# A change to a kernel

A Trainium2 kernel in raw Bass for eight cores. Each change is traced through the code before it is run; then its result is given, and at the end why.

## The inputs

From the reference program:

~~~python
D_MODEL = 1024
BATCH = 4
SEQ = 4096
DEPTH = 1
DEC_BATCH = 16
DEC_SEQ = 32
CHUNK = 64
GLA_HEADS = 4
GLA_DK = 128
GLA_DV = 256
GLA_KEY = GLA_HEADS * GLA_DK
GLA_VAL = GLA_HEADS * GLA_DV
GLA_RANK = 16
GLA_TAU = 16.0
CONV_DIM = D_MODEL
CONV_W = 3
D_FF = -(-8 * D_MODEL // (3 * 256)) * 256
N_MOD = 6
EPS = 1e-6
IN_SIZES = (GLA_KEY, GLA_KEY, GLA_VAL, GLA_VAL, GLA_RANK, CONV_DIM, CONV_DIM, CONV_DIM, D_MODEL, D_MODEL)
IN_DIM = sum(IN_SIZES)
def setup_inputs(seed: int = 0) -> dict:
    key = jax.random.key(seed)
    ks = jax.random.split(key, 24)
    f32 = jnp.float32
    D = D_MODEL
    def nrm(k, shape, scale):
        return jax.random.normal(k, shape, f32) * scale
    return {
        'x_prompt': nrm(ks[0], (BATCH, SEQ, D), 1.0),
        'x_sample': nrm(ks[1], (DEC_BATCH, DEC_SEQ, D), 1.0),
        'c_prompt': nrm(ks[2], (BATCH, D), 1.0),
        'c_sample': nrm(ks[3], (DEC_BATCH, D), 1.0),
        'state_gla': nrm(ks[4], (DEPTH, DEC_BATCH, GLA_HEADS, GLA_DK, GLA_DV), 0.5),
        'cache_conv': nrm(ks[5], (DEPTH, DEC_BATCH, CONV_W - 1, CONV_DIM), 1.0),
        'w_mod': nrm(ks[6], (DEPTH, D, N_MOD * D), 0.5 * D ** -0.5),
        'b_mod': nrm(ks[7], (DEPTH, N_MOD * D), 0.02),
        'norm1_g': 1.0 + nrm(ks[8], (DEPTH, D), 0.02),
        'w_in': nrm(ks[9], (DEPTH, D, IN_DIM), D ** -0.5),
        'w_alpha': nrm(ks[10], (DEPTH, GLA_RANK, GLA_KEY), GLA_RANK ** -0.5),
        'b_alpha': nrm(ks[11], (DEPTH, GLA_KEY), 0.02),
        'gla_norm_g': 1.0 + nrm(ks[12], (DEPTH, GLA_DV), 0.02),
        'w_gla_out': nrm(ks[13], (DEPTH, GLA_VAL, D), GLA_VAL ** -0.5),
        'conv_w': nrm(ks[14], (DEPTH, CONV_W, CONV_DIM), CONV_W ** -0.5),
        'conv_b': nrm(ks[15], (DEPTH, CONV_DIM), 0.02),
        'w_conv_out': nrm(ks[16], (DEPTH, CONV_DIM, D), CONV_DIM ** -0.5),
        'w_o': nrm(ks[17], (DEPTH, D, D), D ** -0.5),
        'norm2_g': 1.0 + nrm(ks[18], (DEPTH, D), 0.02),
        'w_ffn_in': nrm(ks[19], (DEPTH, D, 2 * D_FF), D ** -0.5),
        'w_ffn_out': nrm(ks[20], (DEPTH, D_FF, D), D_FF ** -0.5),
        'norm_f_g': 1.0 + nrm(ks[21], (D,), 0.02),
    }
~~~

## The kernel

This version passes the check below. Parts that the changes do not touch are left out, as marked.

~~~python
import itertools
import numpy as np
from contextlib import ExitStack
import concourse.bass as bass
import concourse.mybir as mybir
from concourse.bass_utils import run_bass_kernel_spmd
F32 = mybir.dt.float32
BF16 = mybir.dt.bfloat16
AF = mybir.ActivationFunctionType
ALU = mybir.AluOpType
AX = mybir.AxisListType
D = 1024
KT = 8
IN_DIM = 8208
DFF = 2816
NH = 4
EPS = 1e-6
O_Q, O_K, O_V, O_G, O_A, O_CB, O_CC, O_CH, O_GA, O_GB = 0, 512, 1024, 2048, 3072, 3088, 4112, 5136, 6160, 7184
# ... lines 19 to 21 left out
TP = 2048
TM = 2112
TX = 2114
GRP = [(0, 512), (512, 384), (896, 384), (1280, 384), (1664, 448)]
NG = 5
GTILES = [[0, 1, 2, 3], [4, 5, 6], [7, 8, 9], [10, 11, 12], [13, 14, 15, 16]]
TGRP = [g for g in range(NG) for _ in GTILES[g]]
NPB = 4
# ... lines 30 to 36 left out
class Reg:
    __slots__ = ("name", "lw", "rd", "ov")
    def __init__(self, name):
        self.name = name
        self.lw = None
        self.rd = []
        self.ov = []
# ... lines 44 to 46 left out
class Op:
    __slots__ = ("eng", "fn", "deps", "signal", "count", "dma", "dsem", "dval", "idx", "tag", "pos")
    def __init__(self, eng, fn, dma):
        self.eng = eng
# ... lines 51 to 57 left out
class Prog:
# ... lines 59 to 65 left out
    def op(self, eng, fn, reads=(), writes=(), dma=False, pe_acc=False):
# ... lines 67 to 117 left out
    def emit(self, nc, es, final_wait_eng="sp"):
        sems = {e: es.enter_context(nc.semaphore("s_" + e)) for e in self.ENGS}
        dsems = {e: [es.enter_context(nc.semaphore("d_%s%d" % (e, i))) for i in range(self.NDMA[e])]
# ... lines 121 to 133 left out
        def make(e):
            def body(eng):
                waited = {}
                for o in prog.ops[e]:
                    need = {}
                    for d in o.deps:
                        if d.dma:
                            s, v = d.dsem, d.dval
                        else:
                            s, v = sems[d.eng], d.count
# ... lines 144 to 148 left out
                    for k, (s, v) in need.items():
                        eng.wait_ge(s, v)
# ... lines 151 to 156 left out
                if e == final_wait_eng:
                    for e2 in prog.ENGS:
                        n = prog.ndma[e2]
                        for i in range(min(n, prog.NDMA[e2])):
                            cnt = (n - 1 - i) // prog.NDMA[e2] + 1
                            eng.wait_ge(dsems[e2][i], 16 * cnt)
# ... lines 163 to 165 left out
def build():
    nc = bass.Bass("TRN2", target_bir_lowering=False)
    P = Prog()
# ... lines 169 to 173 left out
    xp = din("xp", (NPB * 512, D))
# ... lines 175 to 200 left out
    with es:
        def sb(name, shape, dt=F32):
            return es.enter_context(nc.sbuf_tensor("sb_" + name, list(shape), dt))
        NW = 13
        wring = sb("wring", (128, NW, 1024), BF16)
        wregs = [Reg("w%d" % i) for i in range(NW)]
        held = set()
        wctr = [0]
        A0 = 0
        C0 = KT * TX * 2
        B0 = 17 * 4096
        D0 = B0 + KT * TM * 2
# ... lines 213 to 216 left out
        def view(off, nbytes, dt=BF16):
            v = arena[:, off // 2:(off + nbytes) // 2]
            return v if dt == BF16 else v.bitcast(F32)
        def mreg(name, ranges, grp_):
            r = Reg(name)
            regions.append((r, ranges, grp_))
            return r
        def fm_regs(name, off, nk, width, cols, grp_):
            return [[mreg("%s_%d_%d" % (name, k, i), [(off + (k * width + c0) * 2, off + (k * width + c0 + n) * 2)], grp_)
                     for i, (c0, n) in enumerate(cols)] for k in range(nk)]
        CH = [(i * 128, 128) for i in range(16)] + [(TP, 64)]
        hT = view(A0, KT * TX * 2).rearrange("p (k t) -> p k t", k=KT)
        r_hT = fm_regs("hT", A0, KT, TX, GRP, "hT")
        r_hTh = mreg("hTh", [(A0 + (k * TX + TM) * 2, A0 + (k * TX + TX) * 2) for k in range(KT)], "hT")
        xres = view(A0, 17 * 4096, F32).rearrange("p (n d) -> p n d", d=D)
        r_xres = [[mreg("xres%d_%d" % (i, hf), [(A0 + i * 4096 + hf * 2048, A0 + i * 4096 + hf * 2048 + 2048)], "xres") for hf in range(2)]
                  for i in range(17)]
        ucbT = view(C0, KT * TM * 2).rearrange("p (k t) -> p k t", k=KT)
        r_ucb = fm_regs("ucb", C0, KT, TM, GRP, "ucb")
        qdT = view(B0, NH * TM * 2).rearrange("p (h t) -> p h t", h=NH)
        r_qd = fm_regs("qd", B0, NH, TM, CH, "qk")
        kdT = view(B0 + NH * TM * 2, NH * TM * 2).rearrange("p (h t) -> p h t", h=NH)
        r_kd = fm_regs("kd", B0 + NH * TM * 2, NH, TM, CH, "qk")
        ogT = view(B0, KT * TM * 2).rearrange("p (k t) -> p k t", k=KT)
        r_og = [mreg("og%d" % i, [(B0 + (k * TM + c0) * 2, B0 + (k * TM + c0 + n) * 2) for k in range(KT)], "og") for i, (c0, n) in enumerate(CH)]
        h2T = view(B0, KT * TM * 2).rearrange("p (k t) -> p k t", k=KT)
        r_h2 = fm_regs("h2", B0, KT, TM, GRP, "h2")
        nfg = view(B0, 4096, F32)
        r_nfg = mreg("nfg", [(B0, B0 + 4096)], "nfg")
        mT = view(D0, KT * TM * 2).rearrange("p (k t) -> p k t", k=KT)
        r_mT = fm_regs("mT", D0, KT, TM, GRP, "mT")
        actT = view(D0, 11 * TM * 2).rearrange("p (k t) -> p k t", k=11)
        r_act = fm_regs("act", D0, 11, TM, GRP, "act")
        def ring(name, off, nbytes, n, grp_, dt=BF16):
            vs, rs = [], []
            for i in range(n):
                vs.append(view(off + i * nbytes, nbytes, dt))
# ... lines 254 to 264 stand in the diff
        r_S32 = [mreg("S32_%d" % h, [(D0 + 34816 + h * 1024, D0 + 34816 + (h + 1) * 1024)], "gla") for h in range(NH)]
        Sbf = view(D0 + 38912, 2048).rearrange("p (h v) -> p h v", h=NH)
        r_Sbf = [mreg("Sbf_%d" % h, [(D0 + 38912 + h * 512, D0 + 38912 + (h + 1) * 512)], "gla") for h in range(NH)]
        kdP, r_kdP = [], []
        for i in range(2):
            o_ = C0 + 22528 + i * 4096
            kdP.append(view(o_, 4096).rearrange("p (h t) -> p h t", h=NH))
# ... lines 272 to 280 stand in the diff
        Gbf, r_Gbf = ring("Gbf", C0 + 22528, 2048, NH, "fin")
        bcM, r_bcM = ring("bcM", D0, TM * 4, 2, "gate", F32)
        aT = view(D0 + 40960, TM * 2)
        r_aT = [mreg("aT%d" % i, [(D0 + 40960 + c0 * 2, D0 + 40960 + (c0 + n) * 2)], "gate") for i, (c0, n) in enumerate([(i * 512, 512) for i in range(4)] + [(TP, 64)])]
        gsg, r_gsg = ring("gsg", D0, 2048, 17, "gsg")
        gB1 = view(D0 + 34816, 8192, F32).rearrange("p (a d) -> p a d", a=2)
        r_gB1 = [mreg("gB1_%d" % i, [(D0 + 34816 + i * 4096, D0 + 34816 + (i + 1) * 4096)], "gB1") for i in range(2)]
        Sbfs = view(C0 + 17408, 4096).rearrange("p (s h v) -> p s h v", s=2, h=NH)
        r_Sbfs = [mreg("Sbfs%d" % s, [(C0 + 17408 + s * 2048, C0 + 17408 + (s + 1) * 2048)], "gla") for s in range(2)]
        s0s, r_s0s = ring("s0s", C0 + 21504, 4096, 2, "gla", F32)
        sTm, r_sTm = ring("sTm", D0 + 40960, 1024, 2, "gla")
        kdtm, r_kdtm = ring("kdtm", D0 + 43008, 1024, 2, "gla")
        ogb, r_ogb = ring("ogb", U0, 2048, 2, "gla")
        vtm, r_vtm = ring("vtm", U0 + 4096, 2048, 2, "gla")
        ojunk = view(U0 + 14336, 2048)
        r_ojunk = [mreg("ojunk%d" % h, [(U0 + 14336 + h * 512, U0 + 14336 + (h + 1) * 512)], "gla") for h in range(NH)]
        grow = view(U0, 8192, F32).rearrange("p (a d) -> p a d", a=2)
        r_grow = [mreg("grow%d" % i, [(U0 + i * 4096, U0 + (i + 1) * 4096)], "grow") for i in range(2)]
        ubr, r_ubr = ring("ubr", U0 + 8192, 2056, 2, "conv", F32)
        NU4 = 2 + GRP[4][1] - 64 + 34 * 2
        ub4 = view(U0 + 12304, NU4 * 4, F32)
        r_ub4 = mreg("ub4", [(U0 + 12304, U0 + 12304 + NU4 * 4)], "conv")
        xin, r_xin = ring("xin", U0, 4096, 4, "xin", F32)
        xin2, r_xin2 = ring("xinB", D0 + 21504, 4096, 4, "xin", F32)
        xin, r_xin = xin + xin2, r_xin + r_xin2
        for s_ in (9, 11, 0):
            xin.append(wring[:, s_:s_ + 2, :].rearrange("p a b -> p (a b)").bitcast(F32))
            r_xin.append(Reg("xinW%d" % s_))
            overlap(r_xin[-1], wregs[s_])
            overlap(r_xin[-1], wregs[s_ + 1])
        xnb_, r_xnb = ring("xnb", U0, 2048, 2, "late")
        tmpA, r_tmpA = ring("tmpA", U0 + 4096, 2048, 2, "late", F32)
        gB2 = view(U0 + 8192, 8192, F32).rearrange("p (a d) -> p a d", a=2)
        r_gB2 = [mreg("gB2_%d" % i, [(U0 + 8192 + i * 4096, U0 + 8192 + (i + 1) * 4096)], "late") for i in range(2)]
        for ia in range(len(regions)):
            ra, rga, ga_ = regions[ia]
            for ib in range(ia + 1, len(regions)):
                rb, rgb, gb_ = regions[ib]
                if ga_ != gb_ and any(l1 < h2 and l2 < h1 for (l1, h1) in rga for (l2, h2) in rgb):
                    overlap(ra, rb)
        wa = sb("wa", (128, KT, 16), BF16); r_wa = Reg("wa")
        walpha = sb("walpha", (16, 512), BF16); r_walpha = Reg("walpha")
        vecs = sb("vecs", (128, NV)); r_vecs = Reg("vecs")
        gn = sb("gn", (128, 256)); r_gn = Reg("gn")
        identf = sb("identf", (128, 128)); r_identf = Reg("identf")
        identb = sb("identb", (128, 128), BF16); r_identb = Reg("identb")
        maskT = sb("maskT", (128, 128)); r_maskT = Reg("maskT")
        maskS = sb("maskS", (64, 64)); r_maskS = Reg("maskS")
        rmask = sb("rmask", (128, 576)); r_rmask = Reg("rmask")
        flag = sb("flag", (128, 1)); r_flag = Reg("flag")
        cTf = sb("cTf", (128, KT, 3)); r_cTf = Reg("cTf")
        cTb = sb("cTb", (128, KT, 3), BF16); r_cTb = Reg("cTb")
        modT = sb("modT", (128, 4, KT, 3)); r_modT = [Reg("modT%d" % i) for i in range(4)]
        consts = sb("consts", (128, 4)); r_consts = Reg("consts")
        onesb = sb("onesb", (128, 1), BF16); r_onesb = Reg("onesb")
# ... lines 336 to 342 stand in the diff
        rstdo = sb("rstdo", (128, 2, 4)); r_rstdo = [Reg("rstdo%d" % i) for i in range(2)]
        prevS = sb("prevS", (128, KT, 4)); r_prevS = Reg("prevS")
        ulastS = sb("ulastS", (128, KT, 4)); r_ulastS = Reg("ulastS")
        ulastP = sb("ulastP", (128, KT, 2)); r_ulastP = Reg("ulastP")
        aTp = sb("aTp", (16, 2, 512), BF16); r_aTp = [Reg("aTp%d" % i) for i in range(2)]
        NT4 = 4
        tmpB = sb("tmpB", (128, NT4, 512)); r_tmpB = [Reg("tmpB%d" % i) for i in range(NT4)]
        psum = es.enter_context(nc.psum_tensor("psum", [128, 8, 512], F32))
        r_ps = [Reg("ps%d" % i) for i in range(8)]
        ps_ctr = [0]
        def newbank():
            i = ps_ctr[0] % 8
            ps_ctr[0] += 1
            return i
        def newpair():
            if ps_ctr[0] % 2:
                ps_ctr[0] += 1
            i = ps_ctr[0] % 8
            ps_ctr[0] += 2
            return i
        def psf(b):
            return psum[:, b, :]
        def psf2(b):
            return psum[:, b:b + 2, :].rearrange("p a b -> p (a b)")
        def psb(b):
            return psum[:, b, :].bitcast(BF16)
        sel = sb("sel", (3, 2, 128)); r_sel = Reg("sel")
        ctr = {}
        def rot(name, n):
            i = ctr.get(name, 0) % n
            ctr[name] = ctr.get(name, 0) + 1
            return i
        def dma(eng, out, in_, reads, writes):
            return P.op(eng, lambda e: e.dma_start(out=out, in_=in_), reads=reads, writes=writes, dma=True)
        def act(out, in_, func, reads, writes, bias=None, scale=None, accum_out=None):
            kw = {}
            if bias is not None:
                kw["bias"] = bias
            if scale is not None:
                kw["scale"] = scale
            if accum_out is not None:
                kw["accum_out"] = accum_out
            return P.op("act", lambda e: e.activation(out=out, in_=in_, func=func, **kw), reads=reads, writes=writes)
        def tt(out, in0, in1, op, reads, writes, eng="dve"):
            return P.op(eng, lambda e: e.tensor_tensor(out=out, in0=in0, in1=in1, op=op), reads=reads, writes=writes)
        def ts(out, in0, s1, s2, op0, op1, reads, writes, eng="dve"):
            if s2 is None:
                return P.op(eng, lambda e: e.tensor_scalar(out=out, in0=in0, scalar1=s1, scalar2=None, op0=op0), reads=reads, writes=writes)
            return P.op(eng, lambda e: e.tensor_scalar(out=out, in0=in0, scalar1=s1, scalar2=s2, op0=op0, op1=op1), reads=reads, writes=writes)
        def stt(out, in0, scalar, in1, op0, op1, reads, writes, eng="dve"):
            return P.op(eng, lambda e: e.scalar_tensor_tensor(out=out, in0=in0, scalar=scalar, in1=in1, op0=op0, op1=op1), reads=reads, writes=writes)
        def cp(out, in_, reads, writes, eng="dve"):
            return P.op(eng, lambda e: e.tensor_copy(out=out, in_=in_), reads=reads, writes=writes)
        def mm(out, lhsT, rhs, start, stop, reads, writes):
            return P.op("pe", lambda e: e.matmul(out, lhsT=lhsT, rhs=rhs, start=start, stop=stop), reads=reads, writes=writes)
        def tr(out, in_, ident, reads, writes):
            return P.op("pe", lambda e: e.transpose(out=out, in_=in_, identity=ident), reads=reads, writes=writes)
        class W:
# ... lines 401 to 403 left out
            def lhs(self, k):
                return wring[:, self.s, k * 128:(k + 1) * 128]
# ... lines 406 to 413 left out
        def wfm(part, i, after=()):
            s = wslot()
            dma("pool", wring[:, s, :], wfm_d[FM_OFF[part] + i], reads=after, writes=[wregs[s]])
            return W(s)
# ... lines 418 to 421 left out
        def run(g):
            for _ in g:
                pass
# ... lines 425 to 440 left out
        def spread(gens):
            todo = [[g, n, 0] for g, n in gens]
            while todo:
                e = min(todo, key=lambda x: (x[2] + 0.5) / x[1])
                try:
                    next(e[0])
                    e[2] += 1
                except StopIteration:
                    todo.remove(e)
# ... lines 450 to 471 left out
        mdregs = []
        def mod_fm_gen(parts, bank=newbank):
            for (pi, six, mi) in parts:
                for kk in range(8):
                    u = wfm("md", pi * 8 + kk)
                    b = bank()
                    for k in range(KT):
                        mm(psf(b)[:, 0:3], u.lhs(k), cTb[:, k, :], k == 0, k == KT - 1, [u.reg, r_cTb], [r_ps[b]])
                    col = V_BMOD + six * 8 + kk
                    ts(modT[:, mi, kk, :], psf(b)[:, 0:3], vecs[:, col:col + 1], None, ALU.add, None, [r_ps[b], r_vecs], [r_modT[mi]])
                    mdregs.append(u.reg)
                    yield
                if mi in (1, 3):
                    voff = V_N1 if mi == 1 else V_N2
                    for s_ in range(3):
                        stt(modT[:, mi, :, s_], modT[:, mi, :, s_], 1.0, vecs[:, voff:voff + 8], ALU.add, ALU.mult,
                            [r_modT[mi], r_vecs], [r_modT[mi]])
        def mod_tm_gen():
            cp(sel[0:3, 0, :], identf[0:3, 0:1].broadcast_to([3, 128]), [r_identf], [r_sel])
            cp(sel[0:3, 1, 0:32], identf[0:3, 1:2].broadcast_to([3, 32]), [r_identf], [r_sel])
            cp(sel[0:3, 1, 32:64], identf[0:3, 2:3].broadcast_to([3, 32]), [r_identf], [r_sel])
            for six, gB, r_gB, bo in ((2, gB1, r_gB1, 0), (5, gB2, r_gB2, D)):
                dma("sp", grow[0:3, 1, :], bcp_d[0:3, bo:bo + D], [], [r_grow[1]])
                for k in range(KT):
                    u = wrow(w_mod[k * 128:(k + 1) * 128, six * D:(six + 1) * D])
                    for hf in range(2):
                        mm(psf(6 + hf)[0:3, :], cTb[:, k, :], u.row(hf * 512, 512), k == 0, k == KT - 1, [r_cTb, u.reg], [r_ps[6 + hf]])
                    yield
                for hf in range(2):
                    tt(grow[0:3, 0, hf * 512:(hf + 1) * 512], psf(6 + hf)[0:3, :], grow[0:3, 1, hf * 512:(hf + 1) * 512], ALU.add, [r_ps[6 + hf], r_grow[1]], [r_grow[0]])
                yield
                for ty in range(2):
                    R = 128 if ty == 0 else 64
                    for hf in range(2):
                        b = 6 + hf
                        mm(psf(b)[0:R, :], sel[0:3, ty, 0:R], grow[0:3, 0, hf * 512:(hf + 1) * 512], True, True, [r_sel, r_grow[0]], [r_ps[b]])
                        act(gB[0:R, ty, hf * 512:(hf + 1) * 512], psf(b)[0:R, :], AF.Copy, [r_ps[b]], [r_gB[ty]])
                    yield
        xlast = [0]
        def norm_a(i, after=[]):
            tiles = blk_tiles(i)
            gi = rot("ssq", 4)
            n = len(tiles)
            c0, c1 = gi * 4, gi * 4 + n
            srcs = []
            for j, (src, R) in enumerate(tiles):
                xi = 8 + j if i == NPB + NG - 2 else rot("xin", 8)
                xlast[0] = xi
                xo = rot("xnP", 16) if i < NPB else 16 + rot("xnM", 11)
                dma("sp", xin[xi][0:R, :], src, after, [r_xin[xi]])
                srcs.append((xi, xo, R))
            xts[i] = [(xo, R) for (_, xo, R) in srcs]
            yield
            for j, (xi, xo, R) in enumerate(srcs):
                act(xnP[xo][0:R, :], xin[xi][0:R, :], AF.Square, [r_xin[xi]], [r_xnP[xo], r_ssq[gi]], accum_out=ssq[0:R, gi * 4 + j:gi * 4 + j + 1])
                yield
            act(rstd[:, c0:c1], ssq[:, c0:c1], AF.Ln, [r_ssq[gi], r_consts], [r_rstd[gi]], scale=1.0 / D, bias=consts[:, 0:1])
# ... lines 529 to 535 stand in the diff
            tiles = xts[i]
            np_ = sum(R for _, R in tiles if R == 128)
            ns = sum(R for _, R in tiles if R < 128)
            for kp in range(4):
                b = newbank()
                for kk in range(2):
                    k = kp * 2 + kk
                    c = 0
                    for (xo, R) in tiles:
# ... lines 545 to 550 stand in the diff
                    if ns:
                        runs += [(np_, 32, 1), (np_ + 32, 32, 2)]
                    for (c, n, seq) in runs:
# ... lines 554 to 605 stand in the diff
            for t in range(4):
                ki = pb * 4 + t
# ... lines 608 to 614 stand in the diff
            xs_ = [xts[j // 4][j % 4][0] for j in range(NT)]
            for h in range(NH):
                b = newpair()
                for hf in range(2):
                    for j in range(NT):
                        mm(psf(b + hf), kdtmP[j][:, h * 128:(h + 1) * 128], xnP[xs_[j]][:, hf * 512:(hf + 1) * 512], j == 0, j == NT - 1,
                           [r_kdtmP[j], r_xnP[xs_[j]]], [r_ps[b + hf]])
                        if j % 8 == 7:
                            yield
                    (act(Gbf[h][:, hf * 512:(hf + 1) * 512], psf(b + hf), AF.Copy, [r_ps[b + hf]], [r_Gbf[h]]) if hf else
                     cp(Gbf[h][:, hf * 512:(hf + 1) * 512], psf(b + hf), [r_ps[b + hf]], [r_Gbf[h]]))
            b = newbank()
            for h in range(NH):
                for j in range(NT):
                    mm(psf(b)[:, h:h + 1], kdtmP[j][:, h * 128:(h + 1) * 128], onesb[:, :], j == 0, j == NT - 1, [r_kdtmP[j], r_onesb], [r_ps[b]])
            cp(ksum[:], psf(b)[:, 0:4], [r_ps[b]], [r_ksum])
            yield
        def pre_final_a():
            for h in range(NH):
                b = newbank()
                for k in range(KT):
                    tr(psb(b)[:, k * 128:(k + 1) * 128], Gbf[h][:, k * 128:(k + 1) * 128], identb[:, :], [r_Gbf[h], r_identb], [r_ps[b]])
                tt(GT[:, :, h * 128:(h + 1) * 128], psb(b).rearrange("p (k d) -> p k d", k=KT), modT[:, 1, :, 0:1].broadcast_to([128, KT, 128]), ALU.mult,
                   [r_ps[b], r_modT[1]], [r_GT])
                yield
            b = newbank()
            ti = rot("tmpB", NT4)
            cp(tmpB[:, ti, :].rearrange("p (h d) -> p h d", h=NH), ksum[:].unsqueeze(2).broadcast_to([128, NH, 128]), [r_ksum], [r_tmpB[ti]])
            for h in range(NH):
                mm(psf(b)[:, h * 128:(h + 1) * 128], tmpB[:, ti, h * 128:(h + 1) * 128], identf[:, :], True, True, [r_tmpB[ti], r_identf], [r_ps[b]])
            for k in range(KT):
                stt(GT[:, k, :], psf(b), modT[:, 0, k, 0:1], GT[:, k, :], ALU.mult, ALU.add, [r_ps[b], r_modT[0], r_GT], [r_GT])
            yield
        def pre_final_b(wv):
            bs = [newbank() for _ in range(NH)]
            for k in range(KT):
                for h in range(NH):
                    mm(psf(bs[h])[:, 0:256], GT[:, k, h * 128:(h + 1) * 128], wv[k].row(h * 256, 256), k == 0, k == KT - 1, [r_GT, wv[k].reg], [r_ps[bs[h]]])
# ... lines 653 to 665 left out
        def gate_h(h):
            bi = h % 2
            for i, (c0, n) in enumerate(GG):
                ti = rot("tmpB", NT4)
# ... lines 670 to 674 left out
                P.op("dve", lambda e, c0=c0, n=n, m0=m0, ti=ti: e.tensor_tensor_scan(out=bcM[bi][:, c0:c0 + n], data0=rmask[:, m0:m0 + n], data1=tmpB[:, ti, 0:n],
                                                                                     initial=0.0, op0=ALU.mult, op1=ALU.add),
                     reads=[r_rmask, r_tmpB[ti]], writes=[r_bcM[bi]])
# ... lines 678 to 680 left out
        def qk_h(h, wq, wk):
            bi = h % 2
            for w_, OUT, r_OUT, is_q in ((wq, qdT, r_qd, True), (wk, kdT, r_kd, False)):
                for gi_, (c0, n) in enumerate(GRP):
# ... lines 685 to 687 left out
                    ti = rot("tmpB", NT4)
# ... lines 689 to 696 left out
        def g_gen(wg):
            for t in range(17):
                c0, R = tile_cols(t)
                g_ = TGRP[t]
                for hf in range(2):
# ... lines 702 to 704 left out
                    ti = rot("tmpB", NT4)
# ... lines 706 to 903 left out
        def cache_out(src, nrow, regs_src, dst, bank):
            for half in range(2):
# ... lines 906 to 909 left out
                ti = rot("tmpB", NT4)
# ... lines 911 to 913 left out
        def y_gen(bank):
            for c in range(KT):
                ws = [wfm("ga", c), wfm("go", c), wfm("gb", c), wfm("co", c)]
                for g, (c0, n) in enumerate(GRP):
                    prev = None
                    for i in range(2):
# ... lines 920 to 923 left out
                        ti = rot("tmpB", NT4)
# ... lines 925 to 941 left out
        def wo_gen(wo, filler):
            xv = [xnb_[0], xnb_[1]] + [tmpB[:, i, :].bitcast(BF16) for i in range(2)]
            xg = [r_xnb[0], r_xnb[1], r_tmpB[0], r_tmpB[1]]
            st = {}
# ... lines 946 to 957 left out
            def stats(t):
                R = tile_cols(t)[1]
                gi = rot("ssq", 4)
                sc = gi * 4
                xi = rot("xnb4", 4)
# ... lines 963 to 966 left out
            def scale(t):
                R = tile_cols(t)[1]
                xi, gi = st[t]
                ts(xv[xi][0:R, :], xres[0:R, t, :], rstd[0:R, gi * 4:gi * 4 + 1], None, ALU.mult, None, r_xres[t] + [r_rstd[gi]], [xg[xi]])
            def post(t):
                c0, R = tile_cols(t)
                g_ = TGRP[t]
                xi, gi = st[t]
                for (k0, nk, on_act) in ((0, 4, True), (4, 2, True), (6, 2, False)):
# ... lines 976 to 979 left out
                    for kk in range(nk):
                        k = k0 + kk
                        for (co, nn, seq) in ([(0, 128, 0)] if R == 128 else [(0, 32, 1), (32, 32, 2)]):
                            o_ = h2T[:, k, c0 + co:c0 + co + nn]
                            i_ = psb(b)[:, kk * 128 + co:kk * 128 + co + nn]
# ... lines 985 to 1001 left out
        def ffn1_gen(part):
            for j in range(11):
                jj = part * 11 + j
                w1, w2 = wfm("f1", jj), wfm("f1", 22 + jj)
                for g, (c0, n) in enumerate(GRP):
# ... lines 1007 to 1009 left out
                    ti = rot("tmpB", NT4)
# ... lines 1011 to 1014 left out
                    tt(actT[:, j, c0:c0 + n], psf(bu)[:, 0:n], tmpB[:, ti, 0:n], ALU.mult, [r_ps[bu], r_tmpB[ti]], [r_act[j][g]])
                    yield
        def ffn2_gen(part):
# ... lines 1018 to 1023 left out
            st = {}
            def final(t):
                R = tile_cols(t)[1]
                gi = st[t]
                stt(xres[0:R, t, :], xres[0:R, t, :], rstd[0:R, gi * 4:gi * 4 + 1], nfg[0:R, :], ALU.mult, ALU.mult, r_xres[t] + [r_rstd[gi], r_nfg], r_xres[t])
                dma("sp", y_dst(t), xres[0:R, t, :], r_xres[t], [])
            for t in range(17):
                c0, R = tile_cols(t)
                g_ = TGRP[t]
                ty = 0 if t < NPT else 1
                for hf in range(2):
                    b = newbank()
                    for j in range(11):
                        mm(psf(b)[0:R, :], actT[:, j, c0:c0 + R], us[j].row(hf * 512, 512), j == 0, j == 10, [r_act[j][g_], us[j].reg], [r_ps[b]])
                    ta = rot("tmpA", 2)
                    xr = xres[0:R, t, hf * 512:(hf + 1) * 512]
                    tt(tmpA[ta][0:R, 0:512], psf(b)[0:R, :], gB2[0:R, ty, hf * 512:(hf + 1) * 512], ALU.mult, [r_ps[b], r_gB2[ty]], [r_tmpA[ta]])
                    tt(xr, tmpA[ta][0:R, 0:512], xr, ALU.add, [r_tmpA[ta], r_xres[t][hf]], [r_xres[t][hf]])
                    if part == 1 and hf == 0 and t > 0:
                        final(t - 1)
                if part == 1:
                    gi = rot("ssq", 4)
                    sc = gi * 4
                    st[t] = gi
                    xi = rot("xnb", 2)
                    act(xnb_[xi][0:R, :], xres[0:R, t, :], AF.Square, r_xres[t], [r_xnb[xi], r_ssq[gi]], accum_out=ssq[0:R, sc:sc + 1])
                    act(rstd[0:R, sc:sc + 1], ssq[0:R, sc:sc + 1], AF.Ln, [r_ssq[gi], r_consts], [r_rstd[gi]], scale=1.0 / D, bias=consts[0:R, 0:1])
                    act(rstd[0:R, sc:sc + 1], rstd[0:R, sc:sc + 1], AF.Exp, [r_rstd[gi]], [r_rstd[gi]], scale=-0.5)
# ... lines 1052 to 1097 stand in the diff
        dma("sp", xin[ti][0:4, :], cc0_d[:, :], [], [r_xin[ti]])
        for c in range(KT):
            tr(psf(b)[:, c * 4:(c + 1) * 4], xin[ti][0:4, c * 128:(c + 1) * 128], identf[0:4, 0:4], [r_xin[ti], r_identf], [r_ps[b]])
        cp(prevS[:], psf(b)[:, 0:KT * 4].rearrange("p (c f) -> p c f", f=4), [r_ps[b]], [r_prevS])
        spread([(gate_a(), 5), (itertools.islice(state, 3), 3)])
        spread([(gate_h(0), 5), (state, 4)])
        wq = [wfm("q", h, [r_hT[0][1]]) for h in range(2)]
        for h in range(NH):
            if h + 1 < NH:
                interleave(qk_h(h, wq[h], wk[h]), gate_h(h + 1))
            else:
                interleave(qk_h(h, wq[h], wk[h]), pre_final_a())
            if h + 2 < NH:
                wq.append(wfm("q", h + 2))
        held.clear()
        for s in range(2):
            dma("sp", s0s[s].rearrange("p (h v) -> p h v", h=NH), s0_d[s].rearrange("h p v -> p h v"), [], [r_s0s[s]])
        for s in range(2):
            cp(Sbfs[:, s, :, :], s0s[s].rearrange("p (h v) -> p h v", h=NH), [r_s0s[s]], [r_Sbfs[s]])
            for h in range(NH):
                act(s0s[s][:, h * 256:(h + 1) * 256], s0s[s][:, h * 256:(h + 1) * 256], AF.Copy, [r_s0s[s], r_eb[h]], [r_s0s[s]], scale=eb[:, h, 16 + s:17 + s])
        wg = [wrow(w_in[k * 128:(k + 1) * 128, O_G:O_G + D]) for k in range(KT)]
        run(g_gen(wg))
        conv = conv_gen(mbank)
        next(conv)
        wv = []
        for k in range(KT):
            u = wrow(w_in[k * 128:(k + 1) * 128, O_V:O_V + D])
            held.add(u.s)
            wv.append(u)
        next(conv)
        next(conv)
        next(conv)
        next(conv)
        run(pre_final_b(wv))
        gla = gla_gen(wv)
        spread([(gla, 114), (conv, 75)])
# ... lines 1135 to 1157 left out
def prepare_inputs(ncores, x_prompt, x_sample, c_prompt, c_sample, state_gla, cache_conv, w_mod, b_mod, norm1_g,
# ... lines 1159 to 1161 left out
    half_tok = TP
# ... lines 1163 to 1170 left out
    bcp[:, 0:D] = np.broadcast_to(np.asarray(b_mod[0, 2 * D:3 * D], f), (128, D))
    bcp[:, D:2 * D] = np.broadcast_to(np.asarray(b_mod[0, 5 * D:6 * D], f), (128, D))
    bcp[:, 2 * D:3 * D] = np.broadcast_to(np.asarray(norm_f_g, f), (128, D))
    gnb = np.ascontiguousarray(np.broadcast_to(np.asarray(gla_norm_g[0], f), (128, 256)))
# ... lines 1175 to 1185 left out
    parts = []
    for nm, _ in FM_PARTS:
        if nm in cols:
            o, n = cols[nm]
            parts.append(_fm_tiles(wi[:, o:o + n]))
        elif nm == "go":
            parts.append(_fm_tiles(np.asarray(w_gla_out[0], f)))
        elif nm == "co":
            parts.append(_fm_tiles(np.asarray(w_conv_out[0], f)))
        elif nm == "f1":
            parts.append(_fm_tiles(np.asarray(w_ffn_in[0], f)))
        else:
            parts.append(_fm_tiles(np.concatenate([wm[:, 0:2 * D], wm[:, 3 * D:5 * D]], axis=1)))
    wfm = np.ascontiguousarray(np.concatenate(parts, axis=0))
    wa = np.ascontiguousarray(wi[:, O_A:O_A + 16].reshape(KT, 128, 16).transpose(1, 0, 2).reshape(128, KT * 16))
    shared = dict(wfm=wfm, wa=wa, w_mod=wm, w_in=wi, w_alpha=np.asarray(w_alpha[0], f), w_o=np.asarray(w_o[0], f),
                  w_ffn_out=np.asarray(w_ffn_out[0], f), vecs=vecs, gn=gnb, bcp=bcp, ident=ident, maskT=maskT, maskS=maskS, rmask=rmask)
    in_maps = []
    for c in range(ncores):
        sq, hf = c // 2, c % 2
# ... lines 1206 to 1212 stand in the diff
        m["flag"] = np.full((128, 1), float(hf), f)
        m["s0"] = np.ascontiguousarray(np.asarray(state_gla[0, 2 * c:2 * c + 2], f))
        m["cc0"] = np.ascontiguousarray(np.asarray(cache_conv[0, 2 * c:2 * c + 2], f).reshape(4, D))
        in_maps.append(m)
    return in_maps
def assemble(ncores, res):
    f = np.float32
    nseq = ncores // 2
    half_tok = TP
    y_prompt = np.zeros((nseq, 2 * half_tok, D), f)
    y_sample = np.zeros((2 * ncores, 32, D), f)
    sgp = np.zeros((1, nseq, NH, 128, 256), f)
    ccp = np.zeros((1, nseq, 2, D), f)
    sgs = np.zeros((1, 2 * ncores, NH, 128, 256), f)
    ccs = np.zeros((1, 2 * ncores, 2, D), f)
    for c in range(ncores):
        r = res[c]
        sq, hf = c // 2, c % 2
        y_prompt[sq, hf * half_tok:(hf + 1) * half_tok] = r["ym"]
        y_sample[2 * c:2 * c + 2] = np.asarray(r["ys"]).reshape(2, 32, D)
        if hf == 1:
            sgp[0, sq] = r["sp"]
            ccp[0, sq] = r["cp"]
# ... lines 1236 to 1247 left out
~~~

## The check

Each version is built for the chip and then run in the instruction-level simulator with its race detector on. The run must end, and the outputs must be finite and agree with the reference within bounds. A version can fail by a data race, a semaphore race, a deadlock, NaN or inf, wrong values, a read of memory that it has not written, or a refusal by the build. The simulator fills memory that was never written with NaN and refuses most reads of bytes that still belong to an earlier tile.

## Change 1, to the kernel above

~~~diff
--- before.py
+++ after.py
@@ -254,11 +254,11 @@
                 rs.append(mreg("%s%d" % (name, i), [(off + i * nbytes, off + (i + 1) * nbytes)], grp_))
             return vs, rs
         xnP, r_xnP = ring("xnP", B0, 2048, 16, "pre")
-        for o_, n_ in ((C0, 3), (C0 + 30720, 2), (D0 + 16384, 2), (D0 + 37888, 4)):
+        for o_, n_ in ((C0, 3), (C0 + 30720, 2), (D0 + 16448, 2), (D0 + 37888, 4)):
             xa, xb = ring("xnQ%d" % o_, o_, 2048, n_, "pre")
             xnP, r_xnP = xnP + xa, r_xnP + xb
         hTp, r_hTp = [], []
-        for c_ in (1536, 512, 1024):
+        for c_ in (0, 512, 1024, 1536):
             hTp.append(hT[:, :, c_:c_ + 512])
             r_hTp.append([mreg("hTp%d_%d" % (c_, k), [(A0 + (k * TX + c_) * 2, A0 + (k * TX + c_ + 512) * 2)], "pre") for k in range(KT)])
         S32 = view(D0 + 34816, 4096, F32).rearrange("p (h v) -> p h v", h=NH)
@@ -272,9 +272,18 @@
             r_kdP.append([mreg("kdP%d_%d" % (i, h), [(o_ + h * 1024, o_ + (h + 1) * 1024)], "pre") for h in range(NH)])
         bcP, r_bcP = [], []
         for i in range(2):
-            o_ = D0 + i * 8192
-            bcP.append(view(o_, 8192, F32).rearrange("p (h t) -> p h t", h=NH))
-            r_bcP.append([mreg("bcP%d_%d" % (i, h), [(o_ + h * 2048, o_ + (h + 1) * 2048)], "pre") for h in range(NH)])
+            o_ = D0 + i * 8208
+            bcP.append(view(o_, 8208, F32).rearrange("p (h t) -> p h t", h=NH))
+            r_bcP.append([mreg("bcP%d_%d" % (i, h), [(o_ + h * 2052, o_ + (h + 1) * 2052)], "pre") for h in range(NH)])
+        o_ = C0 + 34816
+        wam = view(o_, 256).rearrange("p (k c) -> p k c", k=KT)
+        r_wam = mreg("wam", [(o_, o_ + 256)], "pre")
+        shb = view(o_ + 256, 16)
+        r_shb = mreg("shb", [(o_ + 256, o_ + 272)], "pre")
+        bk = view(o_ + 288, 16, F32)
+        r_bk = mreg("bk", [(o_ + 288, o_ + 304)], "pre")
+        ba = view(o_ + 320, 4, F32)
+        r_ba = mreg("ba", [(o_ + 320, o_ + 324)], "pre")
         kdtmP, r_kdtmP = ring("kdtmP", C0 + 6144, 1024, 16, "pre")
         GT = view(C0 + 6144, 8192).rearrange("p (k d) -> p k d", k=KT)
         r_GT = mreg("GT", [(C0 + 6144, C0 + 6144 + 8192)], "fin")
@@ -336,7 +345,7 @@
         nbal = sb("nbal", (128, 4)); r_nbal = Reg("nbal")
         ssq = sb("ssq", (128, 16)); r_ssq = [Reg("ssq%d" % i) for i in range(4)]
         rstd = sb("rstd", (128, 16)); r_rstd = [Reg("rstd%d" % i) for i in range(4)]
-        nbP = sb("nbP", (128, 2, 4)); r_nbP = [Reg("nbP%d" % i) for i in range(2)]
+        car = sb("car", (128, NH)); r_car = Reg("car")
         ksum = sb("ksum", (128, 4)); r_ksum = Reg("ksum")
         eb = sb("eb", (128, NH, 18)); r_eb = [Reg("eb%d" % h) for h in range(NH)]
         ssqo = sb("ssqo", (128, 2, 4)); r_ssqo = [Reg("ssqo%d" % i) for i in range(2)]
@@ -529,7 +538,7 @@
             act(rstd[:, c0:c1], rstd[:, c0:c1], AF.Exp, [r_rstd[gi]], [r_rstd[gi]], scale=-0.5)
             yield
             for j, (xi, xo, R) in enumerate(srcs):
-                ts(xnP[xo][0:R, :], xin[xi][0:R, :], rstd[0:R, c0 + j:c0 + j + 1], None, ALU.mult, None, [r_xin[xi], r_rstd[gi]], [r_xnP[xo]])
+                ts(xnP[xo][0:R, :], xin[xi][0:R, :], rstd[0:R, c0 + j:c0 + j + 1], None, ALU.mult, None, [r_xin[xi], r_rstd[gi]], [r_xnP[xo]], eng='dve' if i < 3 else 'pool')
                 if j % 2 == 1:
                     yield
         def norm_b(i, dst, dregs, col0):
@@ -545,6 +554,15 @@
                         tr(psb(b)[:, kk * 512 + c:kk * 512 + c + R], xnP[xo][0:R, k * 128:(k + 1) * 128], identb[0:R, 0:R],
                            [r_xnP[xo], r_identb], [r_ps[b]])
                         c += R
+                if i < NPB:
+                    o_, i_ = dst[:, kp * 2:kp * 2 + 2, 0:512], psb(b).rearrange("p (k c) -> p k c", k=2)
+                    dr = [dregs[kp * 2], dregs[kp * 2 + 1]]
+                    if i < 2 and kp % 2:
+                        act(o_, i_, AF.Copy, [r_ps[b]], dr)
+                    else:
+                        cp(o_, i_, [r_ps[b]], dr)
+                    yield
+                    continue
                 for kk in range(2):
                     k = kp * 2 + kk
                     runs = [(0, np_, 0)]
@@ -554,52 +572,74 @@
                         o_ = dst[:, k, col0 + c:col0 + c + n]
                         i_ = psb(b)[:, kk * 512 + c:kk * 512 + c + n]
                         rr = [r_ps[b], r_modT[1], r_modT[0]]
-                        if kp == 0 or (kp == 2 and i % 2):
+                        if kp == 0 and i < NPB + 1:
                             act(o_, i_, AF.Identity, rr, [dregs[k]], scale=modT[:, 1, k, seq:seq + 1], bias=modT[:, 0, k, seq:seq + 1])
                         else:
                             ts(o_, i_, modT[:, 1, k, seq:seq + 1], modT[:, 0, k, seq:seq + 1], ALU.mult, ALU.add, rr, [dregs[k]])
                 yield
         def norm_t(i):
             if i < NPB:
-                return norm_b(i, hTp[i % 3], r_hTp[i % 3], 0)
+                return norm_b(i, hTp[i % 4], r_hTp[i % 4], 0)
             g = i - NPB
             return norm_b(i, hT, [r_hT[k][g] for k in range(KT)], GRP[g][0])
         def blk_tiles(i):
             if i < NPB:
-                return [(xp[((NPB - 1 - i) * 4 + j) * 128:((NPB - 1 - i) * 4 + j + 1) * 128, :], 128) for j in range(4)]
+                return [(xp[(i * 4 + j) * 128:(i * 4 + j + 1) * 128, :], 128) for j in range(4)]
             return [(xm[t * 128:(t + 1) * 128, :], 128) if t < NPT else (xs[:, :], 64) for t in GTILES[i - NPB]]
         xts = {}
+        def fold_a():
+            cp(shb, modT[:, 0, :, 0], [r_modT[0]], [r_shb])
+            tt(wam, wa[:], modT[:, 1, :, 0:1].broadcast_to([128, KT, 16]), ALU.mult, [r_wa, r_modT[1]], [r_wam])
+            b = newbank()
+            for k in range(KT):
+                mm(psf(b)[0:16, 0:1], wa[:, k, :], shb[:, k:k + 1], k == 0, k == KT - 1, [r_wa, r_shb], [r_ps[b]])
+            cp(ba[0:16, :], psf(b)[0:16, 0:1], [r_ps[b]], [r_ba])
+        def fold_h(h, wk):
+            b = newbank()
+            for k in range(KT):
+                mm(psf(b)[:, 0:1], wk[h].lhs(k), shb[:, k:k + 1], k == 0, k == KT - 1, [wk[h].reg, r_shb], [r_ps[b]])
+            cp(bk[:, h:h + 1], psf(b)[:, 0:1], [r_ps[b]], [r_bk])
+            wr = wring[:, wk[h].s, :].rearrange("p (k d) -> p k d", k=KT)
+            tt(wr, wr, modT[:, 1, :, 0:1].broadcast_to([128, KT, 128]), ALU.mult, [wk[h].reg, r_modT[1]], [wk[h].reg], eng="pool")
+        def halo():
+            for c in range(2):
+                tt(ulastP[:, :, c:c + 1], hTp[0][:, :, 1 - c:2 - c], modT[:, 1, :, 0:1], ALU.mult, r_hTp[0] + [r_modT[1]], [r_ulastP])
+            tt(hT[:, :, TM:TX], ulastP[:], modT[:, 0, :, 0:1].broadcast_to([128, KT, 2]), ALU.add, [r_ulastP, r_modT[0]], [r_hTh])
         def pre_gate(pb):
             st = pb % 2
             b = newbank()
             for k in range(KT):
-                mm(psf(b)[0:16, :], wa[:, k, :], hTp[pb % 3][:, k, :], k == 0, k == KT - 1, [r_wa, r_hTp[pb % 3][k]], [r_ps[b]])
-            cp(aTp[:, st, :], psf(b)[0:16, :], [r_ps[b]], [r_aTp[st]])
+                mm(psf(b)[0:16, :], wam[:, k, :], hTp[pb % 4][:, k, :], k == 0, k == KT - 1, [r_wam, r_hTp[pb % 4][k]], [r_ps[b]])
+            ts(aTp[:, st, :], psf(b)[0:16, :], ba[0:16, 0:1], None, ALU.add, None, [r_ps[b], r_ba], [r_aTp[st]])
+            if pb == 0:
+                P.op("dve", lambda e: e.memset(car[:], 0.0), writes=[r_car])
+            cp(bcP[st][:, :, 0:1], car[:].unsqueeze(2), [r_car], r_bcP[st])
             yield
-            for h in range(NH):
-                ti = rot("tmpB", NT4)
+            def scan(h):
+                P.op("dve", lambda e: e.tensor_tensor_scan(out=bcP[st][:, h, 1:513], data0=consts[:, 1:2].broadcast_to([128, 512]), data1=tmpB[:, h, :],
+                                                           initial=car[:, h:h + 1], op0=ALU.mult, op1=ALU.add),
+                     reads=[r_consts, r_tmpB[h], r_car], writes=[r_bcP[st][h]])
+            for h in range(NH):
                 b = newbank()
                 mm(psf(b), walpha[:, h * 128:(h + 1) * 128], aTp[:, st, :], True, True, [r_walpha, r_aTp[st]], [r_ps[b]])
-                act(tmpB[:, ti, :], psf(b), AF.Exp, [r_ps[b], r_nbal], [r_tmpB[ti]], scale=-1.0, bias=nbal[:, h:h + 1])
-                act(tmpB[:, ti, :], tmpB[:, ti, :], AF.Ln, [r_tmpB[ti], r_consts], [r_tmpB[ti]], bias=consts[:, 1:2])
-                P.op("dve", lambda e, h=h, ti=ti: e.tensor_tensor_scan(out=bcP[st][:, h, :], data0=consts[:, 1:2].broadcast_to([128, 512]), data1=tmpB[:, ti, :],
-                                                                        initial=0.0, op0=ALU.mult, op1=ALU.add),
-                     reads=[r_consts, r_tmpB[ti]], writes=[r_bcP[st][h]])
-                yield
-            if pb == 0:
-                ts(nbP[:, st, :], bcP[st][:, :, 511], -1.0 / 16, None, ALU.mult, None, r_bcP[st], [r_nbP[st]])
-            else:
-                stt(nbP[:, st, :], bcP[st][:, :, 511], -1.0 / 16, nbP[:, 1 - st, :], ALU.mult, ALU.add, r_bcP[st] + [r_nbP[1 - st]], [r_nbP[st]])
+                act(tmpB[:, h, :], psf(b), AF.Exp, [r_ps[b], r_nbal], [r_tmpB[h]], scale=-1.0, bias=nbal[:, h:h + 1])
+                if h % 2:
+                    act(tmpB[:, h - 1:h + 1, :], tmpB[:, h - 1:h + 1, :], AF.Ln, [r_tmpB[h - 1], r_tmpB[h], r_consts], [r_tmpB[h - 1], r_tmpB[h]], bias=consts[:, 1:2])
+                if h >= 2:
+                    scan(h - 2)
+                yield
+            scan(2)
+            scan(3)
+            cp(car[:].unsqueeze(2), bcP[st][:, :, 512:513], r_bcP[st], [r_car])
             yield
         def pre_keys(pb, wk):
             st = pb % 2
+            act(bcP[st][:, :, 0:512], bcP[st][:, :, 0:512], AF.Exp, r_bcP[st], r_bcP[st], scale=-1.0 / 16)
             for h in range(NH):
                 b = newbank()
                 for k in range(KT):
-                    mm(psf(b), wk[h].lhs(k), hTp[pb % 3][:, k, :], k == 0, k == KT - 1, [wk[h].reg, r_hTp[pb % 3][k]], [r_ps[b]])
-                ti = rot("tmpB", NT4)
-                act(tmpB[:, ti, :], bcP[st][:, h, :], AF.Exp, [r_bcP[st][h], r_nbP[st]], [r_tmpB[ti]], scale=1.0 / 16, bias=nbP[:, st, h:h + 1])
-                tt(kdP[st][:, h, :], psf(b), tmpB[:, ti, :], ALU.mult, [r_ps[b], r_tmpB[ti]], [r_kdP[st][h]])
+                    mm(psf(b), wk[h].lhs(k), hTp[pb % 4][:, k, :], k == 0, k == KT - 1, [wk[h].reg, r_hTp[pb % 4][k]], [r_ps[b]])
+                stt(kdP[st][:, h, :], psf(b), bk[:, h:h + 1], bcP[st][:, h, 0:512], ALU.add, ALU.mult, [r_ps[b], r_bk, r_bcP[st][h]], [r_kdP[st][h]])
                 yield
         def pre_ktm(pb):
             st = pb % 2
@@ -608,7 +648,7 @@
                 b = newbank()
                 for h in range(NH):
                     tr(psb(b)[:, h * 128:(h + 1) * 128], kdP[st][:, h, t * 128:(t + 1) * 128], identb[:, :], [r_kdP[st][h], r_identb], [r_ps[b]])
-                cp(kdtmP[ki], psb(b)[:, 0:512], [r_ps[b]], [r_kdtmP[ki]])
+                act(kdtmP[ki], psb(b)[:, 0:512], AF.Copy, [r_ps[b]], [r_kdtmP[ki]])
                 yield
         def pre_state():
             NT = NPB * 4
@@ -1052,46 +1092,63 @@
                 yield
             if part == 1:
                 final(16)
-        run(norm_a(0))
+        NBK = NPB + NG
+        nas = [None] * NBK
+        def begin(i, after):
+            if i < NBK and nas[i] is None:
+                nas[i] = norm_a(i, after)
+                next(nas[i])
+        begin(0, [])
+        md = mod_fm_gen([(0, 0, 0), (1, 1, 1)])
+        def take(g, n):
+            return run(itertools.islice(g, n))
+        take(md, 4)
+        run(nas[0])
         dma("pool", wa[:], wa_d.rearrange("p (k c) -> p k c", c=16), [], [r_wa])
         dma("pool", walpha[:], w_alpha[:, :], [], [r_walpha])
-        run(mod_fm_gen([(0, 0, 0), (1, 1, 1)]))
+        begin(1, [mdregs[3]])
+        take(md, 4)
+        run(norm_t(0))
+        take(md, 4)
+        run(nas[1])
+        take(md, 3)
+        run(norm_t(1))
+        run(md)
         wk = []
         for h in range(NH):
             u = wfm("k", h)
             held.add(u.s)
             wk.append(u)
-        NBK = NPB + NG
-        nas = [None] * NBK
-        def begin(i):
-            if i < NBK and nas[i] is None:
-                nas[i] = norm_a(i, ldafter[0])
-                next(nas[i])
-                ldafter[0] = [r_xin[xlast[0]]]
-        ldafter = [[mdregs[11]]]
-        begin(1)
-        begin(2)
-        run(norm_t(0))
-        cp(hT[:, :, TM:TX], hTp[0][:, :, 510:512], r_hTp[0], [r_hTh])
-        spread([(pre_gate(0), 6), (nas[1], 7)])
+        begin(2, [wk[0].reg])
+        begin(3, [])
         state = pre_state()
-        spread([(norm_t(1), 4), (pre_keys(0, wk), 4), (nas[2], 7)])
+        gates = [pre_gate(pb) for pb in range(NPB)] + [iter(())] * NBK
+        fold_a()
+        run(gates[0])
+        for h in range(NH):
+            fold_h(h, wk)
+        halo()
+        take(nas[2], 5)
+        next(gates[1])
         for s_ in range(0, NBK - 2):
-            parts = []
-            begin(s_ + 3)
-            begin(s_ + 4)
-            parts.append((norm_t(s_ + 2), 4))
+            parts = [(nas[s_ + 2], 3)]
+            if s_ < NPB:
+                parts = [(gates[s_ + 1], 5), (pre_keys(s_, wk), 4)] + parts
+            if s_ == NPB:
+                parts.append((pre_ktm(s_ - 1), 4))
+            spread(parts)
+            begin(s_ + 4, [])
+            parts = [(norm_t(s_ + 2), 4)]
+            if 0 <= s_ - 1 < NPB - 1:
+                parts.append((pre_ktm(s_ - 1), 4))
             if s_ + 3 < NBK:
-                parts.append((nas[s_ + 3], 7))
-            if 0 < s_ < NPB:
-                parts.append((pre_keys(s_, wk), 4))
-            if s_ + 1 < NPB:
-                parts.append((pre_gate(s_ + 1), 6))
-            if 0 <= s_ - 1 < NPB:
-                parts.append((pre_ktm(s_ - 1), 4))
-            if s_ >= NPB + 1:
+                parts.append((itertools.islice(nas[s_ + 3], len(blk_tiles(s_ + 3)) + 1), 5))
+            if s_ >= NPB:
                 parts.append((itertools.islice(state, 5), 5))
             spread(parts)
+            take(gates[s_ + 2], 1)
+        held.clear()
+        wk = [wfm("k", h, [r_hT[0][2]]) for h in range(NH)]
         setup_late()
         b = newbank()
         ti = rot("xin", 8)
@@ -1206,7 +1263,7 @@
         xseq = np.asarray(x_prompt[sq], f)
         m = dict(shared)
         m["xm"] = np.ascontiguousarray(xseq[hf * half_tok:(hf + 1) * half_tok])
-        m["xp"] = np.ascontiguousarray(xseq[0:half_tok])
+        m["xp"] = np.ascontiguousarray(xseq[0:half_tok][::-1])
         m["xs"] = np.ascontiguousarray(np.asarray(x_sample[2 * c:2 * c + 2], f).reshape(64, D))
         cs = np.stack([np.asarray(c_prompt[sq], f), np.asarray(c_sample[2 * c], f), np.asarray(c_sample[2 * c + 1], f)], axis=0)
         m["cT"] = np.ascontiguousarray(cs.reshape(3, KT, 128).transpose(2, 1, 0).reshape(128, KT * 3))
~~~

### Trace

1. Hunks in order.
 - xnQ moves from `D0 + 16384` to `D0 + 16448`; hTp grows to four windows at columns 0, 512, 1024, 1536.
 - bcP becomes 8208 bytes (513 fp32 per head). New views wam, shb, bk, ba sit at `C0 + 34816`.
 - nbP becomes car.
 - norm_a scales on `pool` from block 3 on.
 - norm_b copies unmodulated for `i < NPB`; the act/dve split changes for later blocks.
 - Blocks run forward over a reversed xp. fold_a, fold_h and halo are new; pre_gate, pre_keys and pre_ktm are rewritten.
 - The driver order is rewritten and the k weights are reloaded.
 - The host reverses xp.

2. Bytes. C0 = 8·2114·2 = 33824 and B0 = 69632. xnQ at C0+30720 holds two of 2048 and ends at C0+34816, where wam begins. wam ends at +256, shb spans +256..272, bk +288..304, ba +320..324. The last byte is 33824+35140 = 68964, below 69632. bcP ends at D0+16416, under 16448; xnQ then ends at 20544, under xin2 at 21504. Inside group "pre", where no overlap is registered, nothing collides. Against other groups the ia/ib loop registers the overlaps.

3. hTp lies inside hT. Do norm_t writes for main blocks destroy a window still needed? They are emitted at s_ = i−2. Block 4 (columns 0..511) comes at s_=2, and pre_keys(0) was emitted at s_=0. Block 5 (512..895) comes at s_=3, after keys(1). Block 6 (896..1279) comes at s_=4, after keys(2) at s_=2. Block 7 (1280..1663) comes at s_=5, after keys(3) at s_=3. Every reader precedes its overwriter in program order, and the registers overlap.

4. Is the decay right under reversal? The state needs exp(−Σ_{s>t} softplus/16). Row 0 of block 0 is token 2047. Column 0 of bcP takes car (0 first) and columns 1..512 take the inclusive sum, so columns 0..511 hold the exclusive sum over later tokens. `scale=-1.0 / 16` then gives the factor. car is copied from column 512 after scan(3), so all four scans read the old car as `initial`. Exponents are never positive, so there is no overflow; far tokens go to zero. The old nbP sum gave the same quantity.

5. bcP slot reuse. gate 1's first step is `next(gates[1])`, after gate 0 ended; it writes bcP[1]. A gate has six yields (1+4+1), so five remain for s_=0. keys(0) exponentiates bcP[0] in the same spread. gate 2's first step follows via `take(gates[s_ + 2], 1)` and writes bcP[0] column 0, with car already from gate 1. gate 3 starts at the end of s_=1, after keys(1). At s_=6 `gates[8]` is an empty iterator; the list has 13 entries.

6. tmpB is now indexed by h. Ln at h=1 covers slots 0 and 1, at h=3 slots 2 and 3. scan(0) is emitted at h=2, scan(1) at h=3, the others after. Each scan follows its Ln, and both tmpB registers are named. An SBUF `[128,1]` initial for the scan is a pointer scalar; the Trainium skill's Vector page names a pointer scalar for tensor_tensor_scan. All inputs start at partition 0, so the quadrant hang is not formed.

7. Folding. k = Wᵀ(scale·x + shift). fold_h reads unscaled wk into bk, then the pool tt scales the slot in place, with u.reg in both lists: the matmul precedes the overwrite. modT is final, since takes of 4+4+4+3 leave the 16th step and the `stt` for `run(md)`. `mdregs[3]` exists after four steps. The pool operands are all SBUF, as the skill's PSUM page demands of GpSimd; so are xin, rstd and xnP in norm_a. pre_keys adds bk then multiplies by the decay. wam and ba do the same for alpha, and wa is left intact for the later gate_a. Every new view is written before its first read.

8. The k weights are then scaled by sequence 0; does the main path use them? After the loop `wk = [wfm("k", h, ...)]` loads fresh copies. They are no longer held. Counting from slot 0: 16 md loads and 4 k loads end at slot 6, the reload takes 7..10, and four q loads take 11, 12, 0, 1. That is eight of 13, so no k slot is recycled before qk_h, unless the omitted setup_late loads many. Slots 9 and 10 alias xinW9, and `overlap` orders that.

9. Halo. Old columns 510, 511 were tokens 2046, 2047. Now column c takes window index 1−c: c=0 gives token 2046, c=1 token 2047. Scale, then shift, are applied.

10. xin slots. Blocks 0..3 alternate 0–3 and 4–7; block 4 uses 0–3, begun after nas[2] ends at s_=0. Block 5 (4,5,6) starts after nas[3], block 6 (7,0,1) after nas[4], block 8 (2..5) at s_=4 after nas[5] and nas[4]. norm_a has eight yields: begin takes one, the islice of tiles+1 takes the squares and Exp, and the next spread does the scaling before norm_t. xnP main slots: block 7 takes 26, 16, 17 and block 8 takes 18..21, after the norm_t of blocks 4 and 5.

11. Is a kdP slot overwritten early? keys(2) writes kdP[0] at s_=2, and ktm(0) was at s_=1. keys(3) writes kdP[1] at s_=3, after ktm(1) at s_=2. ktm(3) is in the first spread at s_=4, before state starts, so Gbf over kdP is ordered. The row order of kdtmP and xnP agrees.

12. PSUM pairs held by pre_state across yields. There are 17 yields; 15 fall in the loop. Head 3's pair starts mid s_=6. Afterwards come two norm_t banks, one for prevS and about three of gate_a before the final copy: six, if gate_a takes one per step. The first bank is already copied at s_=6, and the second recurs only on the eighth allocation. setup_late's and gate_a's bodies are left out, so this margin is not fully shown. Earlier heads see about three.

13. DMA semaphores. The old ldafter chain that limited in-flight loads is gone. The skill's DMA page warns against two DMAs in flight sharing one semaphore; how `op` guards its ring of dsems is in lines left out. The s0s and wrow loads show no such chain, so the guard is not visibly the caller's.

14. Weighing. No fault is found in the printed lines. The riskiest new access is the in-place scaling of wk, closed by u.reg in the matmul's reads and by the reload. Residual doubt lies in the bank margin and the unseen semaphore ring. A pass is the forecast.

Verdict before the run: it passes the check (chance of passing: 83 in 100).

### Result

The version passed the check. It also gave the right result on a Trainium2 chip.

## Why change 1 passed

A near version read memory that it had not written, or went out of bounds:

~~~text
RuntimeError: Attempt to read data for sbuf tensor sb_arena (id: 7) accessed memory that's uninitialized
~~~

From that version to this one:

~~~diff
--- before.py
+++ after.py
@@ -1135,8 +1135,10 @@
             if s_ < NPB:
                 parts = [(gates[s_ + 1], 5), (pre_keys(s_, wk), 4)] + parts
+            if s_ == NPB:
+                parts.append((pre_ktm(s_ - 1), 4))
             spread(parts)
             begin(s_ + 4, [])
             parts = [(norm_t(s_ + 2), 4)]
-            if 0 <= s_ - 1 < NPB:
+            if 0 <= s_ - 1 < NPB - 1:
                 parts.append((pre_ktm(s_ - 1), 4))
             if s_ + 3 < NBK:
~~~

The place most easily broken is the last key block's transposes. `pre_state` multiplies over all 16 `kdtmP` tiles: its first step reads tiles 0 to 7, its second 8 to 15. Tiles 12 to 15 are written by `pre_ktm(3)`. The change starts `state` at `if s_ >= NPB:`, so at s_=4. The old driver also ran `pre_ktm(3)` in the s_=4 spread, but `s_ >= NPB + 1` kept `state` out of it.

Here `if s_ == NPB:` puts `pre_ktm(3)` in the first spread of s_=4. `spread` drains its generators before returning, so all four tiles are issued before `state` begins. `< NPB - 1` drops the copy in the second spread.

The near version kept it in the second spread beside `state`. With weights 4 and 5, one `pre_ktm` step precedes the second `state` step, so `kdtmP[13]` is read with no earlier write. Registers order only accesses already issued, so a read issued before its writer gets no wait. The message names `sb_arena`, uninitialized, but no address: that tile is the likely first one. The deciding rule, issue order of writer before reader, comes from the code; the message confirms it.

The trace in hindsight. The forecast was right. Step 11 decided it: "ktm(3) is in the first spread at s_=4, before state starts". It used that only for "Gbf over kdP" and never said that the second `state` step needs `kdtmP` 12 to 15. Step 14 then ranked the `wk` scaling as the riskiest access.

Step 10 is false in "norm_a has eight yields": that holds for four-tile blocks; the three-tile blocks 5, 6 and 7 have 1+3+1+1 = six. Its conclusion stands.

Step 8's slot count assumes the unprinted `wslot` and `setup_late`; step 12's bank margin assumes the unprinted `gate_a` body; step 13 leaves the DMA semaphore guard open. The pass closes these for the simulator, and the chip run gave right results too.

To carry over. When a software-pipelined driver starts a consumer generator one trip earlier, run the interleaver's turns for that trip and check that each tile the consumer reads has its writer issued before it, not merely in the same spread.
